# Flat, wider buffers for the split FFN input, and the last activation buffer declared first in its pool

A Trainium2 kernel in Tile, reviewed for correctness before it was run.

## The reference

~~~python
import jax, jax.numpy as jnp
from jax import lax
import numpy as np
D_MODEL = 2048
BATCH = 1
SEQ = 256
DEPTH = 1
CTX_LEN = 256
GRID_W = 64
N_MIXERS = 3
MIXER_NA = 0
MIXER_GMLP = 1
MIXER_CONV = 2
NA_HEADS = 16
HEAD_DIM = D_MODEL // NA_HEADS
WIN_H = 8
WIN_W = 16
QROWS = 2
GM_WIDTH = 2 * D_MODEL
GM_GROUPS = 16
GM_GROUP_DIM = GM_WIDTH // GM_GROUPS
GM_CHUNK = 128
FFN_DIM = 5504
N_MOD = 6
EPS = 1e-6
kernel_name = 'hybrid_na_gmlp_shortconv_dit_block'
def rms_norm(x, g):
    x32 = x.astype(jnp.float32)
    y = x32 * lax.rsqrt(jnp.mean(x32 * x32, axis=-1, keepdims=True) + EPS)
    return (y * g.astype(jnp.float32)).astype(x.dtype)
def adaln(cond, w, b):
    return jnp.split(jax.nn.silu(cond) @ w + b, N_MOD, axis=-1)
def modulate(x, shift, scale):
    return x * (1.0 + scale) + shift
def dwconv3(z, w, b=None):
    zp = jnp.pad(z, ((0, 0), (1, 1), (0, 0)))
    y = zp[:, :-2] * w[0] + zp[:, 1:-1] * w[1] + zp[:, 2:] * w[2]
    return y if b is None else y + b
def neighbourhood_attention(h, hc, w_qkv, q_g, k_g, rpb, w_o, ctx_out):
    bn, n, d = h.shape
    rows = n // GRID_W
    kh = min(WIN_H, rows)
    nb = min(kh + QROWS - 1, rows)
    n_blk = rows // QROWS
    qw = QROWS * GRID_W
    nk = nb * GRID_W
    scale = HEAD_DIM ** -0.5
    def project(t):
        q, k, v = jnp.split(t @ w_qkv, 3, axis=-1)
        sh = (t.shape[0], t.shape[1], NA_HEADS, HEAD_DIM)
        return rms_norm(q.reshape(sh), q_g), rms_norm(k.reshape(sh), k_g), v.reshape(sh)
    q, k, v = project(h)
    qc, kc, vc = project(hc)
    kg = k.reshape(bn, rows, GRID_W, NA_HEADS, HEAD_DIM)
    vg = v.reshape(bn, rows, GRID_W, NA_HEADS, HEAD_DIM)
    q_row_off = jnp.repeat(jnp.arange(QROWS), GRID_W)
    q_col = jnp.tile(jnp.arange(GRID_W), QROWS)
    k_row_off = jnp.repeat(jnp.arange(nb), GRID_W)
    k_col = jnp.tile(jnp.arange(GRID_W), nb)
    c_start = jnp.clip(q_col - WIN_W // 2, 0, GRID_W - WIN_W)
    col_ok = (k_col[None, :] >= c_start[:, None]) & (k_col[None, :] < c_start[:, None] + WIN_W)
    dc_idx = jnp.clip(k_col[None, :] - q_col[:, None], -(WIN_W - 1), WIN_W - 1) + WIN_W - 1
    def block(args):
        blk, qb = args
        r0 = blk * QROWS
        q_row = r0 + q_row_off
        r_start = jnp.clip(q_row - kh // 2, 0, rows - kh)
        band0 = jnp.minimum(jnp.clip(r0 - kh // 2, 0, rows - kh), rows - nb)
        k_row = band0 + k_row_off
        kb = lax.dynamic_slice_in_dim(kg, band0, nb, axis=1).reshape(bn, nk, NA_HEADS, HEAD_DIM)
        vb = lax.dynamic_slice_in_dim(vg, band0, nb, axis=1).reshape(bn, nk, NA_HEADS, HEAD_DIM)
        ok = col_ok & (k_row[None, :] >= r_start[:, None]) & (k_row[None, :] < r_start[:, None] + kh)
        dr_idx = jnp.clip(k_row[None, :] - q_row[:, None], -(WIN_H - 1), WIN_H - 1) + WIN_H - 1
        bias = rpb[:, dr_idx, dc_idx].astype(jnp.float32)
        s_lat = jnp.einsum('bqhd,bkhd->bhqk', qb, kb).astype(jnp.float32) * scale + bias
        s_lat = jnp.where(ok, s_lat, -jnp.inf)
        s_ctx = jnp.einsum('bqhd,bchd->bhqc', qb, kc).astype(jnp.float32) * scale
        p = jax.nn.softmax(jnp.concatenate([s_lat, s_ctx], axis=-1), axis=-1).astype(vb.dtype)
        return (jnp.einsum('bhqk,bkhd->bqhd', p[..., :nk], vb)
                + jnp.einsum('bhqc,bchd->bqhd', p[..., nk:], vc))
    q_blocks = q.reshape(bn, n_blk, qw, NA_HEADS, HEAD_DIM).transpose(1, 0, 2, 3, 4)
    o = lax.map(block, (jnp.arange(n_blk), q_blocks))
    y = o.transpose(1, 0, 2, 3, 4).reshape(bn, n, d) @ w_o
    yc = None
    if ctx_out:
        s = jnp.einsum('bqhd,bkhd->bhqk', qc, kc).astype(jnp.float32) * scale
        p = jax.nn.softmax(s, axis=-1).astype(vc.dtype)
        yc = jnp.einsum('bhqk,bkhd->bqhd', p, vc).reshape(bn, hc.shape[1], d) @ w_o
    return y, yc
def chunk_gmlp(h, w_in, v_g, w_s, b_s, w_out):
    bn, n, _ = h.shape
    u, v = jnp.split(jax.nn.gelu(h @ w_in), 2, axis=-1)
    v = rms_norm(v, v_g)
    vch = v.reshape(bn, n // GM_CHUNK, GM_CHUNK, GM_GROUPS, GM_GROUP_DIM)
    sv = jnp.einsum('gij,bnjgd->bnigd', w_s, vch) + b_s.T[None, None, :, :, None]
    return (u * sv.reshape(bn, n, GM_WIDTH)) @ w_out
def short_conv(h, w_in, conv_w, w_out):
    b_gate, c_gate, xv = jnp.split(h @ w_in, 3, axis=-1)
    return (b_gate * dwconv3(c_gate * xv, conv_w)) @ w_out
def conv_ffn(h, w_up, conv_w, conv_b, w_down):
    gate, up = jnp.split(dwconv3(h @ w_up, conv_w, conv_b), 2, axis=-1)
    return (jax.nn.silu(gate) * up) @ w_down
def setup_inputs(seed: int = 0) -> dict:
    key = jax.random.key(seed)
    keys = iter(jax.random.split(key, 40))
    def nrm(shape, s):
        return jax.random.normal(next(keys), shape, jnp.float32) * s
    d = D_MODEL
    n_na = len(range(MIXER_NA, DEPTH, N_MIXERS))
    n_gm = len(range(MIXER_GMLP, DEPTH, N_MIXERS))
    n_sc = len(range(MIXER_CONV, DEPTH, N_MIXERS))
    return {
        'x': nrm((BATCH, SEQ, d), 1.0),
        'c': nrm((BATCH, d), 1.0),
        'ctx': nrm((BATCH, CTX_LEN, d), 1.0),
        'c_ctx': nrm((d,), 1.0),
        'norm_mix_g': 1.0 + nrm((DEPTH, d), 0.1),
        'norm_ffn_g': 1.0 + nrm((DEPTH, d), 0.1),
        'w_ada': nrm((DEPTH, d, N_MOD * d), 0.5 * d ** -0.5),
        'b_ada': nrm((DEPTH, N_MOD * d), 0.02),
        'na_w_qkv': nrm((n_na, d, 3 * d), d ** -0.5),
        'na_q_g': 1.0 + nrm((n_na, HEAD_DIM), 0.1),
        'na_k_g': 1.0 + nrm((n_na, HEAD_DIM), 0.1),
        'na_rpb': nrm((n_na, NA_HEADS, 2 * WIN_H - 1, 2 * WIN_W - 1), 0.2),
        'na_w_o': nrm((n_na, d, d), d ** -0.5),
        'gm_w_in': nrm((n_gm, d, 2 * GM_WIDTH), d ** -0.5),
        'gm_v_g': 1.0 + nrm((n_gm, GM_WIDTH), 0.1),
        'gm_w_s': nrm((n_gm, GM_GROUPS, GM_CHUNK, GM_CHUNK), GM_CHUNK ** -0.5),
        'gm_b_s': 1.0 + nrm((n_gm, GM_GROUPS, GM_CHUNK), 0.1),
        'gm_w_out': nrm((n_gm, GM_WIDTH, d), GM_WIDTH ** -0.5),
        'sc_w_in': nrm((n_sc, d, 3 * d), d ** -0.5),
        'sc_conv_w': nrm((n_sc, 3, d), 3 ** -0.5),
        'sc_w_out': nrm((n_sc, d, d), d ** -0.5),
        'ffn_w_up': nrm((DEPTH, d, 2 * FFN_DIM), d ** -0.5),
        'ffn_conv_w': nrm((DEPTH, 3, 2 * FFN_DIM), 3 ** -0.5),
        'ffn_conv_b': nrm((DEPTH, 2 * FFN_DIM), 0.02),
        'ffn_w_down': nrm((DEPTH, FFN_DIM, d), FFN_DIM ** -0.5),
    }
def reference(x, c, ctx, c_ctx, norm_mix_g, norm_ffn_g, w_ada, b_ada,
              na_w_qkv, na_q_g, na_k_g, na_rpb, na_w_o,
              gm_w_in, gm_v_g, gm_w_s, gm_b_s, gm_w_out,
              sc_w_in, sc_conv_w, sc_w_out,
              ffn_w_up, ffn_conv_w, ffn_conv_b, ffn_w_down):
    cond_lat = c[:, None, :]
    cond_ctx = c_ctx[None, None, :]
    for i in range(DEPTH):
        last = i == DEPTH - 1
        m, j = i % N_MIXERS, i // N_MIXERS
        sh1, sc1, g1, sh2, sc2, g2 = adaln(cond_lat, w_ada[i], b_ada[i])
        h = modulate(rms_norm(x, norm_mix_g[i]), sh1, sc1)
        hc = None
        if (not last) or m == MIXER_NA:
            csh1, csc1, cg1, csh2, csc2, cg2 = adaln(cond_ctx, w_ada[i], b_ada[i])
            hc = modulate(rms_norm(ctx, norm_mix_g[i]), csh1, csc1)
        if m == MIXER_NA:
            y, yc = neighbourhood_attention(h, hc, na_w_qkv[j], na_q_g[j], na_k_g[j],
                                            na_rpb[j], na_w_o[j], not last)
        elif m == MIXER_GMLP:
            y = chunk_gmlp(h, gm_w_in[j], gm_v_g[j], gm_w_s[j], gm_b_s[j], gm_w_out[j])
            yc = None if last else chunk_gmlp(hc, gm_w_in[j], gm_v_g[j], gm_w_s[j], gm_b_s[j], gm_w_out[j])
        else:
            y = short_conv(h, sc_w_in[j], sc_conv_w[j], sc_w_out[j])
            yc = None if last else short_conv(hc, sc_w_in[j], sc_conv_w[j], sc_w_out[j])
        x = x + g1 * y
        hf = modulate(rms_norm(x, norm_ffn_g[i]), sh2, sc2)
        x = x + g2 * conv_ffn(hf, ffn_w_up[i], ffn_conv_w[i], ffn_conv_b[i], ffn_w_down[i])
        if not last:
            ctx = ctx + cg1 * yc
            hcf = modulate(rms_norm(ctx, norm_ffn_g[i]), csh2, csc2)
            ctx = ctx + cg2 * conv_ffn(hcf, ffn_w_up[i], ffn_conv_w[i], ffn_conv_b[i], ffn_w_down[i])
    return x
_drawn_inputs = setup_inputs
def setup_inputs(seed=0):
    import zlib
    import numpy as np
    out = dict(_drawn_inputs(seed))
    spreads = {}
    factors = {'norm_mix_g': 8.0,
     'b_ada': 3.006,
     'na_q_g': 8.0,
     'na_k_g': 8.0,
     'na_rpb': 8.0,
     'ffn_conv_b': 24.931,
     'norm_ffn_g': 4.387}
    for name, (base, spread) in spreads.items():
        noise = np.random.default_rng([zlib.crc32(name.encode()), seed]).standard_normal(out[name].shape)
        drawn = base * np.exp(spread * noise) if base else spread * noise
        out[name] = __import__('jax').numpy.asarray(drawn.astype(out[name].dtype))
    for name, factor in factors.items():
        out[name] = (out[name] * factor).astype(out[name].dtype)
    return out
~~~

## The kernel before

This version passed the check below.

~~~python
from collections import deque
from contextlib import ExitStack
import concourse.bass as bass
import concourse.tile as tile
from concourse import mybir
from concourse._compat import with_exitstack
from concourse.masks import make_identity
F32 = mybir.dt.float32
F32R = mybir.dt.float32r
AF = mybir.ActivationFunctionType
ALU = mybir.AluOpType
AX = mybir.AxisListType
P = 128
D = 2048
T = 256
KD = D // P
NH = 16
HD = 128
GRID = 64
WIN = 16
FF = 5504
KF = FF // P
CH = 512
KT = 2
RATE, RATE3 = 0.46, 0.36
ADA_RATE = {2: 0.1, 4: 0.5}
WA = 4
EPS = 1e-6
NEG = -1e30
S_C, S_GM, S_GF, S_B, S_QG, S_KG = 0, 32, 48, 64, 160, 161
S_CW = 162
S_CB = S_CW + 3 * 2 * KF
S_END = S_CB + 2 * KF
DOWN = [(0, 512), (512, 512), (1024, 512), (1536, 256), (1792, 256)]
GRAINS = [(0, 1), (1, 1)] + [(k, 2) for k in range(2, 16, 2)]
WO = [[(0, 512, 0, 12), (512, 256, 0, 12)], [(0, 512, 12, 16), (512, 256, 12, 16)]]
WO += [[(768, 512, 0, 16)], [(1280, 512, 0, 16)], [(1792, 256, 0, 16)]]
@with_exitstack
def block_kernel(
    ctx: ExitStack,
    tc: tile.TileContext,
    xT: bass.AP,
    ctxT: bass.AP,
    small: bass.AP,
    rpb: bass.AP,
    w_ada: bass.AP,
    w_qkv: bass.AP,
    w_o: bass.AP,
    w_up: bass.AP,
    w_down: bass.AP,
    out: bass.AP,
):
    nc = tc.nc
    cp = ctx.enter_context(tc.tile_pool(name="cp", bufs=1))
    wp = ctx.enter_context(tc.tile_pool(name="wp", bufs=1))
    big = ctx.enter_context(tc.tile_pool(name="big", bufs=1))
    ps = ctx.enter_context(tc.tile_pool(name="ps", bufs=1, space=bass.MemoryType.PSUM))
    dp = ctx.enter_context(tc.tile_pool(name="dp", bufs=1, space=bass.MemoryType.DRAM))
    def pj():
        return ps.tile([P, CH], F32, tag="pj", name="pj", bufs=4)
    def ms():
        return ps.tile([P, CH], F32, tag="ms", name="ms", bufs=2)
    def mx():
        return ps.tile([P, CH], F32, tag="mx", name="mx", bufs=2)
    turns = []
    def at():
        turns.append(0)
        return (ms, mx)[len(turns) % 2]()
    sm = cp.tile([P, S_END], F32, name="sm")
    nc.sync.dma_start(sm, small)
    ident = cp.tile([P, P], F32, name="ident")
    make_identity(nc, ident)
    ones = cp.tile([P, P], F32, name="ones")
    nc.gpsimd.memset(ones, 1.0)
    mhalf = cp.tile([P, 4], F32, name="mhalf")
    nc.gpsimd.memset(mhalf, -0.5)
    maskt = cp.tile([P, GRID], F32, name="maskt")
    nc.gpsimd.memset(maskt, 0.0)
    for half in range(2):
        rows = slice(GRID * half, GRID * half + GRID)
        lo = maskt[rows, 0 : GRID - WIN]
        nc.gpsimd.affine_select(
            out=lo, in_=lo, pattern=[[1, GRID - WIN]], compare_op=ALU.is_ge, fill=NEG,
            base=WIN // 2, channel_multiplier=-1,
        )
        hi = maskt[rows, WIN:GRID]
        nc.gpsimd.affine_select(
            out=hi, in_=hi, pattern=[[-1, GRID - WIN]], compare_op=ALU.is_ge, fill=NEG,
            base=WIN // 2 - 1 - WIN, channel_multiplier=1,
        )
    sT = cp.tile([P, KD, 2], F32, name="sT")
    nc.scalar.activation(
        sT, sm[:, S_C : S_C + 32].rearrange("p (k two) -> p k two", two=2), AF.Silu
    )
    qg = cp.tile([P, 1], F32, name="qg")
    nc.vector.tensor_scalar_mul(qg, sm[:, S_QG : S_QG + 1], HD ** -0.5)
    kg = sm[:, S_KG : S_KG + 1]
    shT = cp.tile([P, KD, 2], F32, name="shT")
    gsT = cp.tile([P, KD, 2], F32, name="gsT")
    g1T = cp.tile([P, KD], F32, name="g1T")
    sh2T = cp.tile([P, KD], F32, name="sh2T")
    gs2T = cp.tile([P, KD], F32, name="gs2T")
    g2T = cp.tile([P, KD], F32, name="g2T")
    NDR, REP = 7, 66
    rp = cp.tile([NH * NDR, 31], F32, name="rp")
    nc.scalar.dma_start(rp, rpb)
    def wload(src, k0, kn, c0, cn, pool=None):
        if pool:
            w = pool.tile([P, KT, CH], F32, tag="wa", name="wa", bufs=WA)
        else:
            w = wp.tile([P, KT, CH], F32, tag="wr", name="wr", bufs=4)
        nc.sync.dma_start(
            w[:, :kn, :cn],
            src[k0 * P : (k0 + kn) * P, c0 : c0 + cn].rearrange("(k p) f -> p k f", p=P),
        )
        return w
    last = []
    def wpair(src, k0, kn, c0, cn):
        w = wload(src, k0, kn, c0, cn)
        hi = wp.tile([P, KT, CH], F32R, tag="wh", name="wh", bufs=3)
        lo = wp.tile([P, KT, CH], F32R, tag="wl", name="wl", bufs=2)
        a = nc.scalar.copy(hi[:, :kn, :cn], w[:, :kn, :cn])
        b = nc.vector.tensor_tensor(
            out=lo[:, :kn, :cn], in0=w[:, :kn, :cn], in1=hi[:, :kn, :cn].bitcast(F32),
            op=ALU.subtract,
        )
        last[:] = [a.ins, b.ins]
        return hi, lo
    plan = deque()
    for kt, n in GRAINS:
        plan.extend((w_qkv, kt, n, c, CH) for c in (D, 2 * D, 2 * D + CH))
    for g, cols in ((0, (0,)), (1, (D, 0)), (2, (2 * D, D, 0)), (3, (D, 0, 2 * D))):
        for c in cols:
            plan.extend((w_qkv, kt, KT, c + g * CH, CH) for kt in range(0, KD, KT))
    for pieces in WO:
        for c, cn, k_lo, k_hi in pieces:
            plan.extend((w_o, kt, KT, c, cn) for kt in range(k_lo, k_hi, KT))
    for c in range(0, FF, CH):
        for o in (0, FF):
            plan.extend((w_up, kt, KT, o + c, min(CH, FF - c)) for kt in range(0, KD, KT))
    for c, cn in DOWN:
        plan.extend((w_down, kt, min(KT, KF - kt), c, cn) for kt in range(0, KF, KT))
    split = deque()
    def ahead():
        while plan and len(split) < 2:
            split.append((plan[0], wpair(*plan.popleft())))
    def weight(*tile_):
        ahead()
        spec, pair = split.popleft()
        assert spec[1:] == tile_[1:]
        return pair
    def rsqrt_newton(pool, v, n, name, bufs=2):
        r, t = [pool.tile([P, n], F32, tag=name + i, name=name + i, bufs=bufs) for i in "rt"]
        nc.gpsimd.tensor_tensor(out=r, in0=v, in1=mhalf[:, :n], op=ALU.pow)
        nc.vector.tensor_mul(t, r, r)
        nc.vector.scalar_tensor_tensor(
            out=t, in0=t, scalar=-0.5, in1=v, op0=ALU.mult, op1=ALU.mult
        )
        nc.vector.scalar_tensor_tensor(
            out=r, in0=t, scalar=1.5, in1=r, op0=ALU.add, op1=ALU.mult
        )
        return r
    def rstd_rows(pool, sums, name, copy):
        v = pool.tile([P, 2], F32, tag=name + "v", name=name + "v")
        nc.vector.tensor_scalar(
            out=v, in0=sums, scalar1=1.0 / D, scalar2=EPS, op0=ALU.mult, op1=ALU.add
        )
        r = rsqrt_newton(pool, v, 2, name, 1)
        dg = pool.tile([P, 2, P], F32, tag=name + "d", name=name + "d")
        diag = nc.vector.tensor_tensor(
            out=dg, in0=ident.unsqueeze(1).to_broadcast([P, 2, P]),
            in1=r.unsqueeze(2).to_broadcast([P, 2, P]), op=ALU.mult,
        )
        bp = mx()[:, :T]
        nc.tensor.matmul(bp, ones, dg.rearrange("p b t -> p (b t)"), start=True, stop=True)
        rb = pool.tile([P, T], F32, tag=name + "b", name=name + "b")
        copy(rb, bp)
        return rb, bp, diag.ins
    def col_sums(sums, parts):
        for i, sq in enumerate(parts):
            for b in range(2):
                nc.tensor.matmul(
                    sums[:, b : b + 1], sq[:, b * P : (b + 1) * P], ones[:, 0:1],
                    start=(i == 0 and b == 0), stop=(i == len(parts) - 1 and b == 1),
                    skip_group_check=True,
                )
        return sums
    class Pieces(deque):
        credit = rate = 0.0
        def tick(self, rate):
            self.credit += rate
            while self.credit >= 1.0:
                self.credit -= 1.0
                if self:
                    self.popleft()()
        def drain(self):
            while self:
                self.popleft()()
    ada, side = Pieces(), Pieces()
    def ada_tasks(pool, i, c, dst, gcol=None):
        st = {}
        def load(q):
            st[q] = wload(w_ada, q * KT, KT, i * D + c * CH, CH, pool)
        def part(q):
            w = st[q]
            if q == 0:
                st["acc"] = pool.tile([P, CH], F32, tag="acc", name="acc", bufs=2)
            acc = st["acc"]
            for k in range(KT):
                s = sT[:, q * KT + k, 0:1]
                if q == 0 and k == 0:
                    nc.vector.tensor_scalar_mul(acc, w[:, k, :], s)
                else:
                    nc.vector.scalar_tensor_tensor(
                        out=acc, in0=w[:, k, :], scalar=s, in1=acc, op0=ALU.mult, op1=ALU.add
                    )
        def finish():
            acc = st["acc"]
            sp = ms()
            for b in range(4):
                nc.tensor.transpose(sp[:, b * P : (b + 1) * P], acc[:, b * P : (b + 1) * P], ident)
            d = dst[:, 4 * c : 4 * c + 4]
            bc = S_B + i * KD + 4 * c
            nc.vector.tensor_reduce(
                out=d, in_=sp.rearrange("p (b t) -> p b t", t=P), axis=AX.X, op=ALU.add
            )
            nc.vector.tensor_add(d, d, sm[:, bc : bc + 4])
            if gcol is not None:
                nc.vector.scalar_tensor_tensor(
                    out=d, in0=d, scalar=1.0, in1=sm[:, gcol + 4 * c : gcol + 4 * c + 4],
                    op0=ALU.add, op1=ALU.mult,
                )
        return [(lambda q=q: load(q), lambda q=q: part(q)) for q in range(KD // KT)], finish
    def ada_pieces(cols):
        loads = [l for pairs, _ in cols for l, _ in pairs]
        parts = [p for pairs, _ in cols for _, p in pairs]
        n = KD // KT
        def piece(i):
            if i == 0:
                for load in loads[: WA - 1]:
                    load()
            if i + WA - 1 < len(loads):
                loads[i + WA - 1]()
            if i % n == 1 and i > n:
                cols[i // n - 1][1]()
            with tc.issue_after(last[0]), tc.issue_after(last[1]):
                if i < len(parts):
                    parts[i]()
                else:
                    cols[-1][1]()
        return [lambda i=i: piece(i) for i in range(len(parts) + 1)]
    hp = ctx.enter_context(tc.tile_pool(name="hp", bufs=1))
    hh = hp.tile([P, KD, 2 * T], F32R, tag="hh", name="hh")
    hls = [hp.tile([P, KD // 2, 2 * T], F32R, tag=f"hl{i}", name=f"hl{i}") for i in range(2)]
    def hl(kt, t):
        return hls[kt // (KD // 2)][:, kt % (KD // 2), t]
    kctx = ExitStack()
    kv = kctx.enter_context(tc.tile_pool(name="kv", bufs=1))
    xctx = ExitStack()
    xp = xctx.enter_context(tc.tile_pool(name="xp", bufs=1))
    s32 = xp.tile([P, KD, 32], F32, name="s32")
    nc.vector.memset(s32, 0.0)
    nc.scalar.copy(s32[:, :, 0:2], sT)
    xl = big.tile([P, KD, T], F32, tag="row0", name="xl")
    xc = big.tile([P, KD, T], F32, tag="row1", name="xc")
    rpx = kv.tile([P, 4 * CH], F32, tag="kh", name="rpx")
    rpv = rpx[: NH * NDR, : REP * 31]
    nc.gpsimd.tensor_copy(
        rpv.rearrange("p (a b) -> p a b", b=31), rp.unsqueeze(1).to_broadcast([NH * NDR, REP, 31])
    )
    rpd = dp.tile([NH * NDR, REP * 31], F32, name="rpd")
    def stream(xin, src):
        for part in range(4):
            ks = slice(part * KD // 4, (part + 1) * KD // 4)
            nc.sync.dma_start(xin[:, ks, :], src.rearrange("(k p) t -> p k t", p=P)[:, ks, :])
    def stats(xin, name):
        sacc = None
        for kt in range(0, KD, 2):
            sq = xp.tile([P, 2, T], F32, tag="sq", name="sq", bufs=3)
            nc.scalar.activation(sq, xin[:, kt : kt + 2, :], AF.Square)
            if sacc is None:
                sacc = sq
            else:
                nacc = xp.tile([P, 2, T], F32, tag="sacc", name="sacc", bufs=2)
                nc.vector.tensor_add(nacc, sacc, sq)
                sacc = nacc
        sums = col_sums(mx()[:, 0:2], (sacc[:, 0], sacc[:, 1]))
        return rstd_rows(xp, sums, name, nc.vector.tensor_copy)
    def nat(psl, tt0, w, kt0, n, first, last):
        wh, wl = w
        for i, pt in enumerate(psl):
            ts = slice((tt0 + i) * P, (tt0 + i + 1) * P)
            for k in range(n):
                kt = kt0 + k
                a, z = first and k == 0, last and k == n - 1
                nc.tensor.matmul(pt, hh[:, kt, ts], wh[:, k, :], start=a, stop=False)
                nc.tensor.matmul(pt, hh[:, kt, ts], wl[:, k, :], start=False, stop=False)
                nc.tensor.matmul(pt, hl(kt, ts), wh[:, k, :], start=False, stop=z)
            side.tick(side.rate)
            ada.tick(ada.rate)
    def project(c0, nt):
        psl = [pj() for _ in range(nt)]
        ada.rate = ADA_RATE[nt]
        for kt in range(0, KD, KT):
            nat(psl, 0, weight(w_qkv, kt, KT, c0, CH), kt, KT, kt == 0, kt == KD - KT)
        ada.rate = 0.0
        return psl
    kps = [pj() for _ in range(4)]
    loads = []
    def ada_step(b0, nb, work=()):
        ap_ = ms()
        n = 2 * nb * P
        for q in range(4):
            if q < len(work):
                work[q]()
            w = xp.tile([P, 4 * CH], F32, tag="wx", name="wx", bufs=4)[:, : 4 * n]
            for which in range(2):
                c0 = which * D + b0 * P
                load = nc.sync.dma_start(
                    w.rearrange("p (k s f) -> p k s f", k=4, s=2)[:, :, which, :],
                    w_ada[q * CH : (q + 1) * CH, c0 : c0 + n // 2].rearrange("(k p) f -> p k f", p=P),
                )
            loads.append(load.ins)
            for k in range(4):
                nc.tensor.matmul(
                    ap_[32 * k : 32 * k + 32, :n], s32[:, 4 * q + k, :], w[:, k * n : (k + 1) * n],
                    start=(q == 0), stop=(q == 3), tile_position=(0, 32 * k),
                )
        for piece in work[4:]:
            piece()
        ev = xp.tile([P, CH], F32, tag="ev", name="ev")
        nc.scalar.copy(ev[:, :n], ap_[:, :n])
        sp = ms()
        for b in range(2 * nb):
            nc.tensor.transpose(sp[:, b * P : (b + 1) * P], ev[:, b * P : (b + 1) * P], ident)
        blk = slice(b0, b0 + nb)
        spv = sp.rearrange("p (b g c) -> p b c g", g=4, c=32)
        for which, dst in ((0, shT), (1, gsT)):
            bcol = S_B + which * KD + b0
            nc.vector.tensor_reduce(
                out=dst[:, blk, :], in_=spv[:, which * nb : (which + 1) * nb, 0:2, :], axis=AX.X,
                op=ALU.add,
            )
            nc.vector.tensor_tensor(
                out=dst[:, blk, :], in0=dst[:, blk, :],
                in1=sm[:, bcol : bcol + nb].unsqueeze(2).to_broadcast([P, nb, 2]), op=ALU.add,
            )
        nc.vector.scalar_tensor_tensor(
            out=gsT[:, blk, :], in0=gsT[:, blk, :], scalar=1.0,
            in1=sm[:, S_GM + b0 : S_GM + b0 + nb].unsqueeze(2).to_broadcast([P, nb, 2]),
            op0=ALU.add, op1=ALU.mult,
        )
    def modulate(b0, nb, streams=None):
        for st, x_ in streams or ((0, xl), (1, xc)):
            t = slice(st * T, (st + 1) * T)
            for kt in range(b0, b0 + nb):
                nc.vector.scalar_tensor_tensor(
                    out=x_[:, kt, :], in0=x_[:, kt, :], scalar=gsT[:, kt, st : st + 1], in1=rb[st],
                    op0=ALU.mult, op1=ALU.mult,
                )
                sh = shT[:, kt, st : st + 1]
                nc.scalar.activation(hh[:, kt, t], x_[:, kt, :], AF.Identity, bias=sh)
                nc.vector.scalar_tensor_tensor(
                    out=hl(kt, t), in0=x_[:, kt, :], scalar=sh, in1=hh[:, kt, t].bitcast(F32),
                    op0=ALU.add, op1=ALU.subtract,
                )
    vsums = [kv.tile([P, 4, CH], F32, tag=tag, name="vsum") for tag in ("qq", "kl")]
    def first_products(b0, nb):
        st = {}
        def k_pair(h0):
            if h0 == 0:
                st["k"] = weight(w_qkv, b0, nb, D, CH)
            nat(kps[h0 : h0 + 2], h0, st["k"], b0, nb, b0 == 0, b0 + nb == KD)
        def v_pair(g, h0):
            acc, c0 = vsums[g], 2 * D + g * CH
            if h0 == 0:
                st[c0] = weight(w_qkv, b0, nb, c0, CH)
            pr_ = [mx() for _ in range(2)]
            nat(pr_, h0, st[c0], b0, nb, True, True)
            for i in range(2):
                if b0 == 0:
                    nc.scalar.copy(acc[:, h0 + i, :], pr_[i])
                else:
                    nc.vector.tensor_add(acc[:, h0 + i, :], acc[:, h0 + i, :], pr_[i])
        return [
            lambda: k_pair(0), lambda: v_pair(0, 0), lambda: k_pair(2),
            lambda: v_pair(0, 2), lambda: v_pair(1, 0), lambda: v_pair(1, 2),
        ]
    stream(xl, xT)
    rb = [stats(xl, "x")[0]]
    ada_step(*GRAINS[0])
    ahead()
    stream(xc, ctxT)
    modulate(*GRAINS[0], ((0, xl),))
    work = first_products(*GRAINS[0])
    work[0]()
    work[1]()
    rb.append(stats(xc, "c")[0])
    modulate(*GRAINS[0], ((1, xc),))
    for j, grain in enumerate(GRAINS):
        work = first_products(*grain) if j else work[2:]
        if j + 1 < len(GRAINS):
            ada_step(*GRAINS[j + 1], work)
            modulate(*GRAINS[j + 1])
        else:
            for piece in work:
                piece()
    with tc.issue_after(loads[-1]):
        nc.sync.dma_start(rpd, rpv)
    xctx.close()
    oT = big.tile([P, NH, T], F32, tag="row0", name="oT")
    actx = ExitStack()
    ap = actx.enter_context(tc.tile_pool(name="ap", bufs=1))
    def row2k(name):
        return ap.tile([P, CH], F32, tag="r2", name=name, bufs=3)
    def norm_transpose(pt, gcol, dh, dl, t0):
        ss = ap.tile([P, 4], F32, tag="ss", name="ss", bufs=2)
        qn = row2k("qn")
        for h in range(4):
            hc = slice(h * HD, (h + 1) * HD)
            nc.scalar.activation(qn[:, hc], pt[:, hc], AF.Square, accum_out=ss[:, h : h + 1])
        nc.vector.tensor_scalar(
            out=ss, in0=ss, scalar1=1.0 / HD, scalar2=EPS, op0=ALU.mult, op1=ALU.add
        )
        r = rsqrt_newton(ap, ss, 4, "n")
        nc.vector.tensor_tensor(
            out=qn.rearrange("p (h d) -> p h d", d=HD), in0=pt.rearrange("p (h d) -> p h d", d=HD),
            in1=r.unsqueeze(2).to_broadcast([P, 4, HD]), op=ALU.mult,
        )
        tp = at()
        for h in range(4):
            nc.tensor.transpose(tp[:, h * P : (h + 1) * P], qn[:, h * HD : (h + 1) * HD], ident)
        tpv = tp.rearrange("p (h t) -> p h t", t=P)
        nc.scalar.activation(dh[:, :, t0 : t0 + P], tpv, AF.Copy, scale=gcol)
        nc.vector.scalar_tensor_tensor(
            out=dl[:, :, t0 : t0 + P], in0=tpv, scalar=gcol,
            in1=dh[:, :, t0 : t0 + P].bitcast(F32), op0=ALU.mult, op1=ALU.subtract,
        )
    def split_k(kps):
        kh = kv.tile([P, 4, 2 * T], F32R, tag="kh", name="kh")
        kl = kv.tile([P, 4, 2 * T], F32R, tag="kl", name="kl")
        for tt in range(4):
            norm_transpose(kps[tt], kg, kh, kl, tt * P)
        return kh, kl
    def split_q(qps):
        qq = kv.tile([P, 2, 4, T], F32R, tag="qq", name="qq")
        qh, ql = qq[:, 0], qq[:, 1]
        for tt in range(2):
            norm_transpose(qps[tt], qg, qh, ql, tt * P)
        return qh, ql
    def split_v(vps, g):
        vv = (big, ap)[g % 2 == 0].tile([P, 2, 4, CH], F32R, tag=("vv", "row1")[g % 2], name="vv")
        vh, vl = vv[:, 0], vv[:, 1]
        for tt in range(4):
            nc.scalar.copy(vh[:, tt, :], vps[tt])
            nc.vector.tensor_tensor(
                out=vl[:, tt, :], in0=vps[tt], in1=vh[:, tt, :].bitcast(F32), op=ALU.subtract
            )
        return vh, vl
    def split_o(h, o):
        nc.scalar.copy(om[0][:, h, :T], o)
        nc.vector.tensor_tensor(
            out=om[0][:, h, T:], in0=o, in1=om[0][:, h, :T].bitcast(F32), op=ALU.subtract
        )
    om, biases, late = [], {}, []
    def bias(h):
        bt = biases[h] = ap.tile([P, 6, GRID], F32, tag="bt", name="bt", bufs=2)
        for half in range(2):
            nc.sync.dma_start(
                bt[GRID * half : GRID * half + GRID],
                bass.AP(
                    rpd.tensor,
                    rpd.offset + (h * NDR + 1 - half) * REP * 31 + 15,
                    [[30, GRID], [REP * 31, 6], [1, GRID]],
                ),
            )
        nc.gpsimd.tensor_tensor(
            out=bt, in0=bt, in1=maskt.unsqueeze(1).to_broadcast([P, 6, GRID]), op=ALU.add
        )
    bias(0)
    def attention(g, q, k, v):
        (qh, ql), (kh, kl) = q, k
        bank = lambda: ms() if late else at()
        def head(h4):
            h = 4 * g + h4
            st = {}
            def scores(qt):
                with tc.high_priority():
                    if qt == 0:
                        if h + 1 < NH:
                            bias(h + 1)
                        st["bt"] = biases.pop(h)
                        st["ph"] = kv.tile([P, 4, T], F32R, tag="pth", name="pth", bufs=2)
                        st["pl"] = ap.tile([P, 4, T], F32R, tag="ptl", name="ptl", bufs=2)
                    tq = slice(qt * P, (qt + 1) * P)
                    sp = bank()
                    nc.tensor.matmul(sp, qh[:, h4, tq], kh[:, h4, :], start=True, stop=False)
                    nc.tensor.matmul(sp, qh[:, h4, tq], kl[:, h4, :], start=False, stop=False)
                    nc.tensor.matmul(sp, ql[:, h4, tq], kh[:, h4, :], start=False, stop=True)
                    s0 = 2 - 2 * qt
                    nc.vector.tensor_add(
                        sp[:, :T], sp[:, :T],
                        st["bt"][:, s0 : s0 + 4, :].rearrange("p a b -> p (a b)"),
                    )
                    nm = ap.tile([P, 1], F32, tag="nm", name="nm", bufs=2)
                    nc.vector.tensor_reduce(out=nm, in_=sp, axis=AX.X, op=ALU.max, negate=True)
                    pr = row2k("pr")
                    rs = ap.tile([P, 1], F32, tag="rs", name="rs", bufs=2)
                    nc.scalar.activation(pr, sp, AF.Exp, bias=nm, accum_out=rs)
                    nc.vector.reciprocal(rs, rs)
                    nc.scalar.mul(pr, pr, rs)
                    st[qt] = pr
            def turn(qt):
                tq = slice(qt * P, (qt + 1) * P)
                pr, tp = st[qt], ms()
                for kt in range(4):
                    nc.tensor.transpose(
                        tp[:, kt * P : (kt + 1) * P], pr[:, kt * P : (kt + 1) * P], ident
                    )
                tpv = tp.rearrange("p (k q) -> p k q", q=P)
                nc.scalar.copy(st["ph"][:, :, tq], tpv)
                nc.vector.tensor_tensor(
                    out=st["pl"][:, :, tq], in0=tpv, in1=st["ph"][:, :, tq].bitcast(F32),
                    op=ALU.subtract,
                )
            def weigh():
                (vh, vl), ph, pl, op = v[0], st["ph"], st["pl"], bank()
                hc = slice(h4 * HD, (h4 + 1) * HD)
                for kt in range(4):
                    nc.tensor.matmul(
                        op[:, :T], vh[:, kt, hc], ph[:, kt, :], start=(kt == 0), stop=False
                    )
                    nc.tensor.matmul(op[:, :T], vh[:, kt, hc], pl[:, kt, :], start=False, stop=False)
                    nc.tensor.matmul(
                        op[:, :T], vl[:, kt, hc], ph[:, kt, :], start=False, stop=(kt == 3)
                    )
                if g < 3:
                    nc.scalar.copy(oT[:, h, :], op[:, :T])
                else:
                    split_o(h, op[:, :T])
            return scores, turn, weigh
        heads = [head(h4) for h4 in range(4)]
        s = [[lambda f=h[0], t=t: f(t) for t in range(2)] for h in heads]
        t = [[lambda f=h[1], t=t: f(t) for t in range(2)] for h in heads]
        w = [[h[2]] for h in heads]
        seq = s[0] + t[0] + s[1] + t[1]
        if g == 3:
            return [seq, w[0] + s[2] + t[2] + w[1] + s[3] + w[2] + t[3] + w[3]]
        return [seq + w[0] + s[2] + w[1] + t[2] + s[3] + w[2] + t[3] + w[3]]
    cols = [ada_tasks(ap, 2, c, g1T) for c in range(4)]
    cols += [ada_tasks(ap, 4, c, gs2T, S_GF) for c in range(4)]
    cols += [ada_tasks(ap, 3, c, sh2T) for c in range(4)]
    ada.extend(ada_pieces(cols))
    v, v1 = [[split_v([vsums[g][:, tt, :] for tt in range(4)], g)] for g in range(2)]
    kw, qw = [
        oT[:, a : a + 2 * n, :].rearrange("p (t a) c -> p t (a c)", t=n) for a, n in ((8, 4), (4, 2))
    ]
    def out_of_psum(pts, dst):
        for tt, pt in enumerate(pts):
            nc.scalar.copy(dst[:, tt, :], pt)
        return [dst[:, tt, :] for tt in range(len(pts))]
    k = split_k(out_of_psum(kps, kw))
    q = split_q(out_of_psum(project(0, 2), qw))
    for g in range(3):
        side.extend(sum(attention(g, q, k, v), []))
        c0 = (g + 1) * CH
        side.rate = RATE3 if g == 1 else RATE
        if g == 1:
            v = [split_v(project(2 * D + c0, 4), g + 1)]
        if g == 2:
            kq = big.tile([P, 6, CH], F32, tag="row1", name="kq")
            kw, qw = kq[:, :4], kq[:, 4:]
        kps = out_of_psum(project(D + c0, 4), kw)
        qps = project(c0, 2)
        if g != 1:
            qps = out_of_psum(qps, qw)
        side.drain()
        k = split_k(kps)
        q = split_q(qps)
        if g == 0:
            v = v1
    v = []
    early, rest = attention(3, q, k, v)
    side.extend(early)
    side.rate = RATE3
    vps = project(2 * D + c0, 4)
    side.drain()
    v.append(split_v(vps, 3))
    def proj(src, kn, c0, cn, mov, tick, k_lo=0, k_hi=None, pts=None, fold=False):
        nb = cn // P
        pts = pts or [pj() for _ in range(nb)]
        for k0 in range(k_lo, k_hi or kn, KT):
            n = min(KT, kn - k0)
            wh, wl = weight(src, k0, n, c0, cn)
            cells = [(b, slice(b * P, (b + 1) * P), k) for b in range(nb) for k in range(n)]
            for b, bs, k in cells:
                kt = k0 + k
                for t in (slice(0, T), slice(T, 2 * T)) if fold else (slice(0, 2 * T),):
                    m = mov(kt, t)
                    nc.tensor.matmul(
                        pts[b][:, : m.shape[-1]], wh[:, k, bs], m,
                        start=(kt == 0 and t.start == 0), stop=False,
                    )
            for b, bs, k in cells:
                kt = k0 + k
                m = mov(kt, slice(0, T))
                nc.tensor.matmul(
                    pts[b][:, : m.shape[-1]], wl[:, k, bs], m, start=False, stop=(kt == kn - 1)
                )
            tick()
        return pts
    banks = []
    def bank():
        banks.append(0)
        return (ms, ms, pj, pj, pj, pj, mx, mx)[(len(banks) - 1) % 8]()
    om.append(hp.tile([P, NH, 2 * T], F32R, tag="hh", name="om"))
    x1 = hp.tile([P, KD, T], F32, tag="hl0", name="x1")
    nc.sync.dma_start(x1, xT.rearrange("(k p) t -> p k t", p=P))
    sacc2 = ap.tile([P, T], F32, name="sacc2")
    tail = [sacc2]
    def omv(kt, c):
        return om[0][:, kt, c]
    for h in range(12):
        split_o(h, oT[:, h, :])
    xgs = [
        pool.tile([P, 8, 2, T + 2], F32R, tag=tag, name=f"xg_{tag}")
        for pool, tag in ((big, "row1"), (hp, "hl1"))
    ]
    def xg(kt, part):
        return xgs[kt // 8][:, kt % 8, part, :]
    late.append(True)
    side.extend(rest)
    for i, pieces in enumerate(WO):
        fold = i == len(WO) - 1
        if i == 0:
            pts = {c: [(pj, mx)[j]() for _ in range(cn // P)] for j, (c, cn, _, _) in enumerate(pieces)}
        elif i > 1:
            pts = {c: [bank() for _ in range(cn // P)] for c, cn, _, _ in pieces}
        for c, cn, k_lo, k_hi in pieces:
            tick = (lambda: side.tick(cn / 340)) if i == 0 else (lambda: ada.tick(0.6))
            proj(w_o, NH, c, cn, omv, tick, k_lo, k_hi, pts[c], fold)
        if i == 0:
            side.drain()
            continue
        if i == len(WO) - 2:
            ada.drain()
            for j, x_ in enumerate(xgs):
                sh = sh2T[:, 8 * j : 8 * j + 8].unsqueeze(2).to_broadcast([P, 8, 2])
                nc.scalar.copy(x_[:, :, 0, T:], sh)
                nc.vector.tensor_tensor(
                    out=x_[:, :, 1, T:], in0=sh, in1=x_[:, :, 0, T:].bitcast(F32), op=ALU.subtract
                )
        for db, pt in [(c // P + b, pt) for c, _, _, _ in pieces for b, pt in enumerate(pts[c])]:
            for half in range(1 if fold else 2):
                nc.vector.scalar_tensor_tensor(
                    out=x1[:, db, :], in0=pt[:, half * T : (half + 1) * T],
                    scalar=g1T[:, db : db + 1], in1=x1[:, db, :], op0=ALU.mult, op1=ALU.add,
                )
            sq = row2k("sq")[:, :T] if db else sacc2
            nc.scalar.activation(sq, x1[:, db, :], AF.Square)
            if db >= KD - 2:
                tail.append(sq)
            elif db:
                nc.vector.tensor_add(sacc2, sacc2, sq)
            gs = gs2T[:, db : db + 1]
            nc.scalar.activation(xg(db, 0)[:, :T], x1[:, db, :], AF.Copy, scale=gs)
            nc.vector.scalar_tensor_tensor(
                out=xg(db, 1)[:, :T], in0=x1[:, db, :], scalar=gs,
                in1=xg(db, 0)[:, :T].bitcast(F32), op0=ALU.mult, op1=ALU.subtract,
            )
    sums2 = col_sums(ms()[:, 0:2], tail)
    actx.close()
    kctx.close()
    fp = ctx.enter_context(tc.tile_pool(name="fp", bufs=1))
    rb2 = rstd_rows(fp, sums2, "y", nc.scalar.copy)[0]
    hf = hp.tile([P, KD, 2 * T], F32R, tag="hh", name="hf")
    acts = {}
    def act(f, c):
        i = min(f // 8, 3)
        if i not in acts:
            pool, tag = ((big, "row0"), (big, "row1"), (hp, "hl1"), (fp, "act_fp"))[i]
            n = KF - 24 if i == 3 else 8
            acts[i] = pool.tile([P, n, 2 * T], F32R, tag=tag, name=f"act_{tag}")
        return acts[i][:, f - 8 * i, c]
    def normalized(kt):
        t = fp.tile([P, T], F32, tag="t", name="t", bufs=3)
        nc.vector.scalar_tensor_tensor(
            out=t, in0=x1[:, kt, :], scalar=gs2T[:, kt : kt + 1], in1=rb2,
            op0=ALU.mult, op1=ALU.mult,
        )
        sh = sh2T[:, kt : kt + 1]
        nc.scalar.activation(hf[:, kt, :T], t, AF.Identity, bias=sh)
        nc.vector.scalar_tensor_tensor(
            out=hf[:, kt, T:], in0=t, scalar=sh, in1=hf[:, kt, :T].bitcast(F32),
            op0=ALU.add, op1=ALU.subtract,
        )
    def drop(pt):
        t = fp.tile([P, T], F32, tag="t", name="t", bufs=3)
        z = fp.tile([P, T], F32, tag="z", name="z", bufs=4)
        nc.scalar.copy(t, pt[:, T:])
        nc.vector.tensor_add(z, pt[:, :T], t)
        return z
    def drop_late(pt):
        t = fp.tile([P, T], F32, tag="t", name="t", bufs=3)
        z = fp.tile([P, T], F32, tag="z", name="z", bufs=4)
        w = fp.tile([P, 1], F32, tag="w", name="w", bufs=2)
        nc.scalar.copy(w, pt[:, T : T + 1])
        nc.vector.tensor_mul(t, pt[:, :T], rb2)
        nc.scalar.activation(z, t, AF.Identity, bias=w)
        return z
    def conv(z, f):
        y = fp.tile([P, T], F32, tag="y", name="y", bufs=3)
        cw = S_CW + 3 * f
        nc.scalar.activation(
            y, z, AF.Identity, bias=sm[:, S_CB + f : S_CB + f + 1], scale=sm[:, cw + 1 : cw + 2]
        )
        nc.vector.scalar_tensor_tensor(
            out=y[:, 1:], in0=z[:, : T - 1], scalar=sm[:, cw : cw + 1], in1=y[:, 1:],
            op0=ALU.mult, op1=ALU.add,
        )
        nc.vector.scalar_tensor_tensor(
            out=y[:, : T - 1], in0=z[:, 1:], scalar=sm[:, cw + 2 : cw + 3], in1=y[:, : T - 1],
            op0=ALU.mult, op1=ALU.add,
        )
        return y
    gates = {}
    def gate(y, f):
        gates[f] = fp.tile([P, T], F32, tag="gt", name="gt", bufs=5)
        nc.scalar.activation(gates[f], y, AF.Silu)
    def up(y, f):
        nc.vector.tensor_mul(y, y, gates[f])
        nc.scalar.copy(act(f, slice(0, T)), y)
        nc.vector.tensor_tensor(
            out=act(f, slice(T, 2 * T)), in0=y, in1=act(f, slice(0, T)).bitcast(F32),
            op=ALU.subtract,
        )
    def feature(pt, f, fn, fc, drop):
        st = {}
        def a():
            st["z"] = drop(pt)
        def b():
            st["y"] = conv(st["z"], fc)
        def c():
            fn(st["y"], f)
        return a, b, c
    def tick():
        side.tick(1.6)
        ada.tick(0.25)
    later = ada_pieces([ada_tasks(fp, 5, c, g2T) for c in range(4)])
    hfv = lambda kt, c: hf[:, kt, c]
    xgv = lambda kt, c: xg(kt, int(c.start > 0))
    for c0 in range(0, FF, CH):
        cn = min(CH, FF - c0)
        if c0 == CH:
            ada.extend(later)
        for c1, fn, o in ((c0, gate, 0), (FF + c0, up, KF)):
            first = c1 == 0
            if first:
                side.extend([lambda kt=kt: normalized(kt) for kt in range(KD)])
            pts = proj(
                w_up, KD, c1, cn, xgv if first else hfv,
                (lambda: side.tick(2.0)) if first else tick,
                pts=[bank() for _ in range(4)][: cn // P], fold=first,
            )
            side.drain()
            parts = []
            for b, pt in enumerate(pts):
                f = c0 // P + b
                parts.append(feature(pt, f, fn, o + f, drop_late if first else drop))
            for i in range(len(parts) + 2):
                for j, step in ((i, 0), (i - 1, 1), (i - 2, 2)):
                    if 0 <= j < len(parts):
                        side.append(parts[j][step])
    ada.drain()
    def finish(db, pt, fold):
        for half in range(1 if fold else 2):
            nc.vector.scalar_tensor_tensor(
                out=x1[:, db, :], in0=pt[:, half * T : (half + 1) * T], scalar=g2T[:, db : db + 1],
                in1=x1[:, db, :], op0=ALU.mult, op1=ALU.add,
            )
        nc.sync.dma_start(out[db * P : (db + 1) * P, :], x1[:, db, :])
    for c, cn in DOWN:
        fold = (c, cn) == DOWN[-1]
        pts = proj(
            w_down, KF, c, cn, act, lambda: side.tick(0.8),
            pts=[bank() for _ in range(4)][: cn // P], fold=fold,
        )
        side.drain()
        for b, pt in enumerate(pts):
            side.append(lambda db=c // P + b, pt=pt, fold=fold: finish(db, pt, fold))
    side.drain()
def kernel(**inputs):
    import numpy as _np
    import concourse.bacc as _bacc
    import concourse.tile as _tile
    from concourse import mybir as _mybir
    from concourse.bass_utils import run_bass_kernel_spmd as _run
    a = {k: _np.asarray(v) for k, v in inputs.items()}
    def cols(v):
        return _np.asarray(v).reshape(-1, P).T
    c2 = _np.stack([cols(a["c"][0]), cols(a["c_ctx"])], axis=2).reshape(P, 2 * KD)
    cw = _np.stack([cols(a["ffn_conv_w"][0, i]) for i in range(3)], axis=2).reshape(P, -1)
    small = _np.concatenate(
        [
            c2, cols(a["norm_mix_g"][0]), cols(a["norm_ffn_g"][0]), cols(a["b_ada"][0]),
            cols(a["na_q_g"][0]), cols(a["na_k_g"][0]), cw, cols(a["ffn_conv_b"][0]),
        ],
        axis=1,
    )
    arrays = {
        "in_xT": a["x"][0].T, "in_ctxT": a["ctx"][0].T, "in_small": small,
        "in_rpb": a["na_rpb"][0][:, 4:11].reshape(-1, 31), "in_w_ada": a["w_ada"][0], "in_w_qkv": a["na_w_qkv"][0],
        "in_w_o": a["na_w_o"][0], "in_w_up": a["ffn_w_up"][0], "in_w_down": a["ffn_w_down"][0],
    }
    arrays = {k: _np.ascontiguousarray(v) for k, v in arrays.items()}
    nc = _bacc.Bacc("TRN2", target_bir_lowering=False, num_devices=1, dynamic_dma_scratch_size=1024)
    args = [
        nc.dram_tensor(k, v.shape, _mybir.dt.from_np(v.dtype), kind="ExternalInput").ap()
        for k, v in arrays.items()
    ]
    args.append(nc.dram_tensor("out_dram", (D, T), _mybir.dt.float32, kind="ExternalOutput").ap())
    with _tile.TileContext(nc, schedule_with_timeline_sim=True) as tc:
        block_kernel(tc, *args)
    r = _run(nc, [arrays], core_ids=[0])
    return _np.ascontiguousarray(r.results[0]["out_dram"].T)[None]
~~~

## The change

The two buffers that hold the high and low halves of the un-normalised FFN input become flat tiles of `8 * 4 * P + P` columns. They are viewed as eight blocks of two parts of `T + 2` columns through a slice and a `rearrange`. The largest activation buffer, `act_fp`, is declared as soon as the FFN pool opens and entered in `acts` under index 3, so it stands first in that pool. The arithmetic, the weight plan and the order of the products are unchanged.

~~~diff
--- before.py
+++ after.py
@@ -622,9 +622,11 @@
         return om[0][:, kt, c]
     for h in range(12):
         split_o(h, oT[:, h, :])
     xgs = [
-        pool.tile([P, 8, 2, T + 2], F32R, tag=tag, name=f"xg_{tag}")
+        pool.tile([P, 8 * 4 * P + P], F32R, tag=tag, name=f"xg_{tag}")[:, : 16 * (T + 2)].rearrange(
+            "p (k s t) -> p k s t", k=8, s=2
+        )
         for pool, tag in ((big, "row1"), (hp, "hl1"))
     ]
     def xg(kt, part):
         return xgs[kt // 8][:, kt % 8, part, :]
@@ -671,17 +673,17 @@
     sums2 = col_sums(ms()[:, 0:2], tail)
     actx.close()
     kctx.close()
     fp = ctx.enter_context(tc.tile_pool(name="fp", bufs=1))
+    act_fp = fp.tile([P, KF - 24, 2 * T], F32R, name="act_fp")
     rb2 = rstd_rows(fp, sums2, "y", nc.scalar.copy)[0]
     hf = hp.tile([P, KD, 2 * T], F32R, tag="hh", name="hf")
-    acts = {}
+    acts = {3: act_fp}
     def act(f, c):
         i = min(f // 8, 3)
         if i not in acts:
-            pool, tag = ((big, "row0"), (big, "row1"), (hp, "hl1"), (fp, "act_fp"))[i]
-            n = KF - 24 if i == 3 else 8
-            acts[i] = pool.tile([P, n, 2 * T], F32R, tag=tag, name=f"act_{tag}")
+            pool, tag = ((big, "row0"), (big, "row1"), (hp, "hl1"))[i]
+            acts[i] = pool.tile([P, 8, 2 * T], F32R, tag=tag, name=f"act_{tag}")
         return acts[i][:, f - 8 * i, c]
     def normalized(kt):
         t = fp.tile([P, T], F32, tag="t", name="t", bufs=3)
         nc.vector.scalar_tensor_tensor(
~~~

## The check

The check is the build for the chip, then a run in the instruction-level simulator with its race detector on. The run must end, and the outputs must be finite and agree with the reference within bounds. The ways it can end:

A. it passes
B. a data race: two accesses to the same memory (SBUF, PSUM or DRAM) that nothing orders, a PSUM bank conflict among them
C. a semaphore race: a wait that different increments can meet, or an increment or clear that is not ordered with a wait and can change what the wait sees
D. deadlock or hang: instructions wait on each other for ever, whether the build finds the cycle, the simulator stops, or the run times out
E. NaN or inf turns up in an output or on the way
F. wrong values: finite, but they differ from the reference by more than the check allows
G. a read of memory that was never written or still holds another tile's data, or an access out of bounds
H. the build refuses the kernel: no space, an operand or instruction that the hardware rules do not allow, or a check of the builder such as low-precision accumulation
I. the chip stops the program with an error

## The review, before the run

**View of `xgs`.** The slice `[:, : 16 * (T + 2)]` is 4128 columns. With `k=8, s=2` the rearrange leaves `t` = 258, which is the old shape. `xg(kt, part)`, the shift columns `x_[:, :, 0, T:]` and the bitcast index it as before. The new columns 4128 to 4223 are neither written nor read, so no NaN comes from them. Slicing a fresh tile and rearranging it is already done with `wx` and `rpx`. Safe.

**Slot reuse.** In `row1` the order is still `xc`, `vv`, `kq`, `vv`, `xg`, `act`. In `hl1` it is still `hls[1]`, `xg`, `act`. Activations for features 8 to 15 are first written after the first gate product has read `xg`, as before. Safe.

**`act_fp`.** It is the only tile of its tag, and a tile takes its slot at its first write, so the early call adds no wait. `act(f, c)` still maps `f >= 24` to index 3, and 43 − 24 = 19 blocks is unchanged. The small FFN tiles move to other addresses over the closed `kv` and `ap` pools. Tile orders that reuse through releases, as it did before. Safe.

**PSUM and semaphores.** Neither bank rotation nor matmul flags change. Tile generates the waits.

**Numerics.** Same operands, same order.

**SBUF space.** A tag is as large as its largest tile. `xg` was already the largest in `row1` and `hl1`, at 4128 × 4 = 16512 bytes against 16384 or less for the others. It is now 4224 × 4 = 16896, so each tag grows by 384 bytes and the total by 768 per partition. Both pools stay open for the whole kernel.

Bytes per partition after the change, small tiles rounded up to 32:
- `cp`: 4160.
- `wp`: `wr` 4 × 4096, `wh` 3 × 4096, `wl` 2 × 4096 = 36864.
- `big`: 16384 + 16896 = 33280.
- `hp`: 32768 + 16384 + 16896 = 66048.
- `kv`: `kh`, `kl`, `qq` at 8192 each and `pth` 2 × 4096 = 32768.

These sum to 173120. Three pools then come and go on top:
- `xp` adds about 51392, giving 224512.
- `fp` replaces `kv` and adds about 76960, giving 217312.
- `ap` adds `r2` 6144, `vv` 16384, `bt` 3072, `ptl` 8192, `wa` 16384, `acc` 4096, `sacc2` 1024 and about 320 of small tiles. That is 55616, giving **228736**.

The SBUF page of the Trainium skill gives 224 KiB per partition, 229376 bytes, less a DMA descriptor scratch that is normally 16 KiB. The kernel passes `dynamic_dma_scratch_size=1024`. Read as bytes per partition, this leaves 228352.

The old version needed 227968 and fitted with 384 to spare. The new one is over by 384. Rounding does not rescue it: with no padding at all the sum is still about 228456. A 2048-byte scratch would not have held the old version either, which supports this reading of the parameter.

The place that deserves the least trust is the `ap` phase with `kv` still open, under the widened `pool.tile([P, 8 * 4 * P + P], F32R, ...)`. The doubt left is whether the scratch really costs 1024 bytes on each partition. If it costs 640 or less, the kernel fits and nothing else looks wrong.

Chances: A 27%, B 2%, C 1%, D 2%, E 0.5%, F 1%, G 1.5%, H 64.5%, I 0.5%.

Forecast: H

## The result

The version was refused by the build.

~~~text
ValueError: Not enough space for pool "ap" with 54.3125 kb per partition, max_allocated=0 in MemoryType.SB. There was 53.78125 kb per partition left
  Pool allocated at kernel.py:413
  line 825, in kernel: block_kernel(tc, *args)
~~~

## The repair

A later version passed the same check. Against the failing version:

~~~diff
--- before.py
+++ after.py
@@ -616,7 +616,7 @@
     om.append(hp.tile([P, NH, 2 * T], F32R, tag="hh", name="om"))
     x1 = hp.tile([P, KD, T], F32, tag="hl0", name="x1")
     nc.sync.dma_start(x1, xT.rearrange("(k p) t -> p k t", p=P))
-    sacc2 = ap.tile([P, T], F32, name="sacc2")
+    sacc2 = row2k("sacc2")[:, :T]
     tail = [sacc2]
     def omv(kt, c):
         return om[0][:, kt, c]
~~~

## Why

The build ran out of SBUF when it placed pool "ap". The cause is the wider tile in `xgs`: `pool.tile([P, 8 * 4 * P + P], F32R, tag=tag, name=f"xg_{tag}")`. Before the change the tile was `[P, 8, 2, T + 2]`, which is 4128 columns or 16512 bytes per partition. It is now 4224 columns or 16896 bytes. The extra 96 columns are cut off at once by `[:, : 16 * (T + 2)]` and are never used.

A tag is as large as its largest tile. In tag "row1" of `big` and tag "hl1" of `hp`, `xg` is that tile; the others there are 16384 bytes or less. So each tag grew by 384 bytes, 768 in all. Both pools stay open for the whole kernel, so the loss reaches every later pool, although `xg` itself is first written in the output projection, after the last attention pieces have been emitted.

`ap` opens on top of `cp`, `wp`, `big`, `hp` and `kv`, and its own size did not change:
- `r2`: 3 × 2048 = 6144
- `vv`: 16384
- `bt`: 2 × 1536 = 3072
- `ptl`: 2 × 4096 = 8192
- `wa`: 4 × 4096 = 16384
- `acc`: 2 × 2048 = 4096
- `sacc2`: 1024
- `ss`, the two Newton tiles, `nm` and `rs`, padded: 320

The sum is 55616 bytes, exactly the 54.3125 kb of the message. The message gives 53.78125 kb left, which is 55072 bytes. The pool is 544 bytes too large. Adding back the 768 bytes gives 55840 left for the old version, 224 more than `ap` needs. That agrees with the old version passing.

The repair replaces `sacc2 = ap.tile([P, T], F32, name="sacc2")` by `sacc2 = row2k("sacc2")[:, :T]`. The accumulator now takes one of the three slots of tag "r2", so `ap` loses 1024 bytes. It needs 54592 against 55072, with 480 to spare. This is a real cure: the pool is smaller, and the wide `xg` tiles stay.

It is also the only changed line. The early `act_fp` and the new `acts` dictionary had nothing to do with the failure. `fp` opens after `actx.close()` and `kctx.close()`, and `act_fp` was in it before with the same size.

Sharing the tag is sound but tight. `sacc2` is first written at `db == 0`, after `side.drain()` has emitted the last `pr` tiles. From then on it holds one slot until `col_sums(ms()[:, 0:2], tail)`. The `sq` tiles for `db` 1 to 13 rotate through the other two, each free after its `tensor_add`. The two for `db` 14 and 15 are kept in `tail`, which makes three slots held at once and no later request for the tag. The repaired version passed the whole check.

The evidence does not settle the last 160 bytes. The visible open pools sum to 173120, and with 55072 left that makes 228192. That is 1184 below 229376, of which `dynamic_dma_scratch_size=1024` would explain 1024. Giving `xgs` the flat width `16 * (T + 2)` should also restore the old sizes (not run).

## On a chip

The build stops before there is a program, so nothing reaches a chip. The bound still comes from the memory: the SBUF page of the Trainium skill gives 224 KiB per partition less a DMA scratch. The tiles open at that point sum to 228736 bytes, 640 below 229376, so it is the space reserved beside them that keeps this layout from fitting, and the message shows that it does not fit in what the builder had left.

## The review in hindsight

The review was right in the letter, the pool and the line. The deciding step was to see that `xg` was already the largest tile in both tags, so that "each tag grows by 384 bytes and the total by 768 per partition", and then to add up every pool open beside `ap`. Its 55616 for `ap` is the tool's 54.3125 kb to the byte.

One figure was too generous. "Read as bytes per partition, this leaves 228352" takes the 1024-byte scratch as the only deduction. The message implies 228192, so 160 bytes more are taken by something not in the kernel's own tiles. The shortfall is 544 and not 384, and the old version had 224 to spare and not 384. The closing condition, that a scratch of 640 or less would fit, is off by the same 160. None of this changes the result, because the true limit is tighter than the one assumed.

## What to carry to other kernels

When a tile is widened under a shared tag, compare it with the largest tile of that tag: if it already was the largest, every extra byte, padded and times `bufs`, is charged for as long as the pool stays open, even columns that are sliced off and never used. Then add up all pools open at the fullest phase, which may lie far from the edited lines; here a pool whose code was not touched was the one refused. A kernel that fits with a few hundred bytes to spare can be broken by two growths of 384 bytes, so count in bytes, with the padding, and allow for some space the kernel does not name. Before moving a long-lived tile into a rotating tag to save space, check that the slots held at the same time stay within `bufs`.
